# A change to a kernel

A Trainium2 kernel in raw Bass. Each change is traced through the code before it is run; then its result is given, and at the end why.

## The inputs

From the reference program:

~~~python
D_MODEL = 1024
BATCH = 1
SEQ = 1024
DEPTH = 1
HEAD_DIM = 64
N_HEADS = 8
N_KV_HEADS = 2
GQA_GROUP = N_HEADS // N_KV_HEADS
WINDOW = 128
BLOCK = 128
ROT_DIM = HEAD_DIM // 4
ROPE_THETA = 500000.0
ATTN_WIDTH = N_HEADS * HEAD_DIM
KV_WIDTH = N_KV_HEADS * HEAD_DIM
CHUNK = 128
G_GROUPS = 8
G_GROUP_DIM = 64
G_WIDTH = G_GROUPS * G_GROUP_DIM
Q_END = ATTN_WIDTH
K_END = Q_END + KV_WIDTH
V_END = K_END + KV_WIDTH
Z_END = V_END + 2 * G_WIDTH
GA_END = Z_END + D_MODEL
IN_COLS = GA_END + D_MODEL
N_GROUPS = 4
EXPERTS_PER_GROUP = 8
N_EXPERTS = N_GROUPS * EXPERTS_PER_GROUP
TOP_K = 2
D_EXPERT = 512
EPS = 1e-5
NEG_INF = -1e30
kernel_name = "hybrid_swa_sink_chunked_gmlp_hier_moe"
_drawn_inputs = setup_inputs
def setup_inputs(seed: int = 0) -> dict:
    key = jax.random.key(seed)
    ks = jax.random.split(key, 24)
    n = lambda k, shape, scale: jax.random.normal(k, shape, jnp.float32) * scale
    return {
        "x": n(ks[0], (BATCH, SEQ, D_MODEL), 1.0),
        "norm1_g": 1.0 + n(ks[1], (DEPTH, D_MODEL), 0.05),
        "w_in": n(ks[2], (DEPTH, D_MODEL, IN_COLS), D_MODEL ** -0.5),
        "attn_sinks": n(ks[3], (DEPTH, N_HEADS), 1.0),
        "gmlp_ln_g": 1.0 + n(ks[4], (DEPTH, G_WIDTH), 0.05),
        "gmlp_ln_b": n(ks[5], (DEPTH, G_WIDTH), 0.05),
        "gmlp_ws": n(ks[6], (DEPTH, G_GROUPS, CHUNK, CHUNK), CHUNK ** -0.5),
        "gmlp_bs": 1.0 + n(ks[7], (DEPTH, G_GROUPS, CHUNK), 0.1),
        "w_attn_branch": n(ks[8], (DEPTH, ATTN_WIDTH, D_MODEL), ATTN_WIDTH ** -0.5),
        "w_gmlp_branch": n(ks[9], (DEPTH, G_WIDTH, D_MODEL), G_WIDTH ** -0.5),
        "w_out": n(ks[10], (DEPTH, D_MODEL, D_MODEL), D_MODEL ** -0.5),
        "norm2_g": 1.0 + n(ks[11], (DEPTH, D_MODEL), 0.05),
        "router_group_w": n(ks[12], (DEPTH, D_MODEL, N_GROUPS), D_MODEL ** -0.5),
        "router_group_b": n(ks[13], (DEPTH, N_GROUPS), 0.01),
        "router_expert_w": n(ks[14], (DEPTH, D_MODEL, N_EXPERTS), D_MODEL ** -0.5),
        "router_expert_b": n(ks[15], (DEPTH, N_EXPERTS), 0.01),
        "expert_w_gate": n(ks[16], (DEPTH, N_EXPERTS, D_MODEL, D_EXPERT), D_MODEL ** -0.5),
        "expert_w_up": n(ks[17], (DEPTH, N_EXPERTS, D_MODEL, D_EXPERT), D_MODEL ** -0.5),
        "expert_w_down": n(ks[18], (DEPTH, N_EXPERTS, D_EXPERT, D_MODEL), D_EXPERT ** -0.5),
        "final_norm_g": 1.0 + n(ks[19], (D_MODEL,), 0.05),
    }
def setup_inputs(seed=0):
    import zlib
    import numpy as np
    out = dict(_drawn_inputs(seed))
    spreads = {}
    factors = {'attn_sinks': 6.922, 'router_group_b': 5.232, 'router_expert_b': 4.779}
    for name, (base, spread) in spreads.items():
        noise = np.random.default_rng([zlib.crc32(name.encode()), seed]).standard_normal(out[name].shape)
        drawn = base * np.exp(spread * noise) if base else spread * noise
        out[name] = __import__('jax').numpy.asarray(drawn.astype(out[name].dtype))
    for name, factor in factors.items():
        out[name] = (out[name] * factor).astype(out[name].dtype)
    return out
~~~

## The kernel

This version passes the check below. Parts that the changes do not touch are left out, as marked.

~~~python
from contextlib import ExitStack
import numpy as np
import concourse.bass as bass
from concourse import mybir
F32 = mybir.dt.float32
F32R = mybir.dt.float32r
BF16 = mybir.dt.bfloat16
I32 = mybir.dt.int32
ACT = mybir.ActivationFunctionType
ALU = mybir.AluOpType
AX_X = mybir.AxisListType.X
P = 128
SEQ = 1024
D = 1024
KT = D // P
TILES = SEQ // P
HEADS, KV_HEADS, HD = 8, 2, 64
PAIRS = HEADS // KV_HEADS
ROT = HD // 4
QKV = HEADS * HD + 2 * KV_HEADS * HD
GW = 512
GROUPS = 8
# ... lines 23 to 28 left out
NE = N_GRP * PER_GRP
F = 512
EPS = 1e-5
NEG = -1e30
# ... lines 33 to 38 stand in the diff
SLAB_A, SLAB_B, SLAB_C0, SLAB_C1, SLAB_E0, SLAB_E1, SLAB_O, SLAB_X = 0, 3, 7, 10, 13, 16, 19, 23
SLAB_TAIL = SLAB_X + 6 * NE - 2
SLAB_OVER = SLAB_TAIL + 2
C_ID, C_IOTA, C_TRI, C_COS, C_SIN = 0, 128, 256, 384, 512
C_REV32, C_REV4, C_IOTA32, C_P, C_TILE, C_J = 640, 672, 676, 708, 709, 717
C_END = C_J + MAX_OVER + 1
# ... lines 45 to 65 left out
    before = np.where(p[:, None] < p[None], 0, NEG)
# ... lines 67 to 72 left out
def wait(eng, sem, count):
    if type(count) is int and count <= 0:
        return
    eng.wait_ge(sem, count)
def wait_apart(eng, sem, count, carrier, more=()):
    apart = type(count) is not int
    if apart:
        eng.drain()
    for s, c in [(sem, count), *more]:
# ... lines 82 to 88 stand in the diff
    body(0, 1, False, False)
    for work in between[1:]:
        work()
# ... lines 92 to 97 stand in the diff
          w_gmlp_branch, w_out, norm2_g, router_group_w, router_group_b, router_expert_w,
          router_expert_b, expert_w_gate, expert_w_up, expert_w_down, final_norm_g, consts, masks,
          out, debug):
    def scratch(name, cols):
        if name in debug:
            return debug[name]
        return nc.dram_tensor(name, (SEQ, cols), F32, kind="Internal").ap()
    qkv_d = scratch("qkv_d", QKV)
    z_d = scratch("z_d", 2 * GW)
    ao_d = scratch("ao_d", HEADS * HD)
    g_d = scratch("g_d", GW)
    am_d = scratch("am_d", D)
    mixed_d = scratch("mixed_d", D)
    h2_d = scratch("h2_d", D)
    acc_d = scratch("acc_d", D)
    x_rows = x[0]
    out_rows = out[0]
# ... lines 115 to 118 left out
    slabs = [win[:, 0:4, 0:HALF], win[:, 4:8, 0:HALF], win[:, :, HALF:QKV]]
# ... lines 120 to 130 left out
    with ExitStack() as ctx:
# ... lines 132 to 135 left out
        def sem(name):
            return ctx.enter_context(nc.semaphore(name))
        raw = sb("raw", [P, RAW_SLOTS, SLAB])
# ... lines 139 to 145 left out
        arena = sb("arena", [P, 6144])
        con = sb("con", [P, C_END])
# ... lines 148 to 151 left out
        wsT = sb("wsT", [P, GROUPS, P])
# ... lines 153 to 155 left out
        g1 = sb("g1", [P, KT])
# ... lines 157 to 163 left out
        mhalf = sb("mhalf", [P, 1])
        epsc = sb("epsc", [P, 1])
        scrap = sb("scrap", [P, 1])
        scrap_a = sb("scrap_a", [P, 1])
        meansq = sb("meansq", [P, 2])
        rstd = sb("rstd", [P, TILES])
        hrstd = sb("hrstd", [P, TILES])
        rstd2 = sb("rstd2", [P, 2])
        lnst = sb("lnst", [P, 6])
        lnmv = sb("lnmv", [P, 2, 2])
        lnrs = sb("lnrs", [P, 2])
        ident = con[:, C_ID:C_ID + P]
        pX = ps("pX", [P, 2, HALF])
        pA = [ps("pA0", [P, 2, HALF]), ps("pA1", [P, 2, HALF])]
        p6 = ps("p6", [P, HALF])
        p7 = ps("p7", [P, HALF])
        def area(base, at, *shape):
            n = int(np.prod(shape))
            v = base[:, at:at + n]
            if len(shape) == 1:
                return v
            names = "abc"[:len(shape)]
            return v.rearrange(f"p ({' '.join(names)}) -> p {' '.join(names)}", **dict(zip(names, shape)))
        a_x = area(arena, 0, 2, D)
        a_junk = area(arena, 2048, 512).bitcast(BF16)
        a_rot = area(arena, 2560, 2, 160)
        a_qkv = area(arena, 2880, 2, QKV)
        m_in = area(arena, 4416, M_END)
        b_qT = area(arena, 0, PAIRS, P)
        b_kT = area(arena, 512, KV_HEADS, 2 * P)
# ... lines 194 to 226 stand in the diff
        e_grow = sb("e_grow", [P, 1], I32)
# ... lines 228 to 233 left out
        o_sel = sb("o_sel", [P, NE])
# ... lines 235 to 242 stand in the diff
            "x_turned", "xgt_done", "sq_done", "eps_done", "rstd_done"))
        tile_done, act_evac, dve_evac, rope_done = (sem(n) for n in ("tile_done", "act_evac", "dve_evac", "rope_done"))
        qkv_out = [sem("qkv_out0"), sem("qkv_out1")]
        qkv_in = [sem("qkv_in0"), sem("qkv_in1")]
        qk_turned, qT_done, kT_done, s_done, nmax_done, exp_done, p_turned, pT_done, pv_done, o_done = (sem(n) for n in (
            "qk_turned", "qT_done", "kT_done", "s_done", "nmax_done", "exp_done", "p_turned", "pT_done", "pv_done", "o_done"))
        sink_arg, sink_exp, zv_done, hrstd_done = sem("sink_arg"), sem("sink_exp"), sem("zv_done"), sem("hrstd_done")
        z_out = [sem("z_out0"), sem("z_out1")]
        ao_out = [sem("ao_out0"), sem("ao_out1")]
        src_in = [sem("src_in0"), sem("src_in1")]
        z_in = [sem("z_in0"), sem("z_in1")]
        am_in = [sem("am_in0"), sem("am_in1")]
        g_out = [sem("g_out0"), sem("g_out1")]
        gate_out = [sem("gate_out0"), sem("gate_out1")]
        src_turned, hi_src, lo_src = (sem(n) for n in ("src_turned", "hi_src", "lo_src"))
# ... lines 258 to 264 stand in the diff
        r_dve, r_act, r_pe, route_done = sem("r_dve"), sem("r_act"), sem("r_pe"), sem("route_done")
        pos_copied, hot_done, tab_done, tab_read, row_copied, xs_in, xs_turned, hi_xs, lo_xs = (sem(n) for n in (
            "pos_copied", "hot_done", "tab_done", "tab_read", "row_copied", "xs_in", "xs_turned", "hi_xs", "lo_xs"))
# ... lines 268 to 275 stand in the diff
        def expert_slab(e, j):
            if type(e) is int and e == 0:
                return SLAB_X + j, 0
            if type(e) is int and e == NE:
                return SLAB_TAIL + j - 4, 0
            return SLAB_X - 2 + j, e
        def over_slab(item, j):
            return SLAB_OVER + j, item
        def freed(base, times=0):
# ... lines 285 to 295 left out
        def rows(t):
            return bass.ds(t * P, P)
        def split_hi(act, base, times=0):
# ... lines 299 to 301 left out
        def split_lo(dve, base, times=0):
# ... lines 303 to 307 left out
        def slab_ready(pe, base, times=0):
# ... lines 309 to 319 left out
        def _(sp):
            def load(src, base, times=0):
                wait(sp, hi_conv, base + times * 6 - RAW_SLOTS + 1)
                wait(sp, lo_conv, base + times * 6 - RAW_SLOTS + 1)
                dst = raw[:, base % RAW_SLOTS, :].rearrange("p (k n) -> p k n", n=src.shape[-1])
                sp.dma_start(dst, src).then_inc(raw_in[base % RAW_SLOTS], 16)
# ... lines 326 to 341 stand in the diff
            n_over = sp.value_load(over_n[0:1, 0:1], min_val=0, max_val=MAX_OVER)
            with sp.Fori(0, MAX_OVER) as item:
                with sp.If(n_over > item):
                    e = sp.value_load(over_ei[0:1, bass.ds(item, 1)], min_val=0, max_val=NE - 1)
# ... lines 346 to 360 stand in the diff
            pool.dma_start(bs[:], gmlp_bs).then_inc(small_in, 16)
            pool.dma_start(sinks[:], attn_sinks.broadcast_to([P, HEADS])).then_inc(small_in, 16)
            pool.dma_start(router_w[:, :, 0:N_GRP], router_group_w[0].rearrange("(k p) n -> p k n", p=P)).then_inc(small_in, 16)
# ... lines 364 to 366 left out
            def inverse_root(src, eps_sem, eps_count, dst, done):
                nc.gpsimd.tensor_tensor(src, src, epsc[:], ALU.add).then_inc(eps_sem, 1)
                wait(pool, eps_sem, eps_count)
                nc.gpsimd.tensor_tensor(dst, src, mhalf[:], ALU.pow).then_inc(done, 1)
            def stage_a(pair, u, first, last):
# ... lines 372 to 479 stand in the diff
                nc.gpsimd.tensor_copy(e_pos[:], pos[:, bass.ds(m, 1), :].rearrange("p a i -> p (a i)")).then_inc(pos_copied, 1)
                wait_apart(pool, pos_copied, m + 1, carry)
# ... lines 482 to 522 left out
            with pool.Fori(0, MAX_OVER) as item:
                with pool.If(n_over > item):
                    one_hot(item + NE, [(over_pos, item + 1)])
                    gather(item + NE)
# ... lines 527 to 551 stand in the diff
                nc.scalar.activation(sth[:, 4 * h:4 * h + 4, :], xgt[:, 4 * h:4 * h + 4, rows(t_next)], ACT.Copy).then_inc(hi_half, 1)
            def square_a(t, u, pair):
                wait(act, x_in[u], 16 * pair + 16)
                wait(act, rstd_done, t - 1)
                wait(act, sq_done, t)
                nc.scalar.activation(a_junk, a_x[:, u, :], ACT.Square, scale=D ** -0.5,
                                     accum_out=meansq[:, u:u + 1]).then_inc(sq_done, 1)
# ... lines 559 to 565 left out
            def stage_a(pair, u, first, last):
                t = 2 * pair + u
                if not last:
                    square_a(t + 1, 1 - u, pair + u)
                    wait(act, xgt_done, t + 2)
                for h in range(2):
                    stage_half(0, 0 if last else t + 1, half_no(0, t + 1, h), h)
                wait(act, half_free, half_no(0, t, 1) + 1)
                wait(act, rstd_done, t + 1)
                wait(act, qkv_out[u], 16 * pair)
                scale = rstd[:, bass.ds(t, 1)]
                nc.scalar.activation(a_qkv[:, u, 0:512].rearrange("p (j m d) -> p m j d", m=2, d=HD),
                                     pA[u][:, 0, :].rearrange("p (m j d) -> p m j d", m=2, d=HD), ACT.Copy, scale=scale)
                nc.scalar.activation(a_qkv[:, u, 512:QKV], pA[u][:, 1, 0:256], ACT.Copy, scale=scale).then_inc(act_evac, 1)
# ... lines 580 to 613 left out
            for c_stage in range(4):
                gmlp = c_stage == 0
                base = 8 * c_stage
                half_stage = 2 + c_stage
                if gmlp:
# ... lines 619 to 625 stand in the diff
                    t = 2 * pair + u
                    wait(act, src_turned, base + t + 1)
                    nc.scalar.copy(bth[:, :, :].rearrange("p k t -> p (k t)"), pX[:, 0, :]).then_inc(hi_src, 1)
                    if gmlp and not last:
                        gelu(t + 1, 1 - u, pair + u)
                    if not (last and c_stage == 3):
                        for h in range(2):
                            stage_half(half_stage, 0 if last else t + 1, half_no(half_stage, t + 1, h), h)
                    wait(act, half_free, half_no(half_stage, t, 1) + 1)
# ... lines 635 to 642 stand in the diff
            def stage_mix(t, h):
                wait(act, mix_turned, 2 * t + h + 1)
# ... lines 645 to 654 left out
            def stage_o(pair, u, first, last):
                t = 2 * pair + u
                if not last:
                    stage_mix(t + 1, 0)
                if not first:
                    h2T(t - 1)
                if not last:
                    stage_mix(t + 1, 1)
                wait(act, x2_done, t + 1)
                wait(act, rstd2_done, t - 1)
                wait(act, sq2_done, t)
                nc.scalar.activation(junk, o_x2, ACT.Square, scale=D ** -0.5, accum_out=meansq[:, u:u + 1]).then_inc(sq2_done, 1)
# ... lines 667 to 721 left out
            with act.Fori(0, MAX_OVER) as item:
                with act.If(n_over > item):
                    stage_xs(item + NE, item)
                    for j in range(6):
                        split_hi(act, *over_slab(item, j))
# ... lines 727 to 739 stand in the diff
            V.memset(epsc[:], EPS)
            V.memset(mhalf[:], -0.5).then_inc(mh_set, 1)
# ... lines 742 to 746 left out
            def x_to_sbuf(t):
                wait(dve, x_turned, t + 1)
                V.tensor_tensor(xgt[:, :, rows(t)], pX[:, :, :].rearrange("p a (k t) -> p (a k) t", t=P),
                                g1[:].unsqueeze(2).broadcast_to([P, KT, P]), ALU.mult).then_inc(xgt_done, 1)
            def stage_half(t_next, n, h):
                wait(dve, hi_half, n + 1)
# ... lines 753 to 759 stand in the diff
# ... lines 760 to 770 left out
            def stage_a(pair, u, first, last):
                t = 2 * pair + u
                if not last:
                    x_to_sbuf(t + 1)
                    wait(dve, xgt_done, t + 2)
                for h in range(2):
                    stage_half(0 if last else t + 1, half_no(0, t + 1, h), h)
                wait(dve, act_evac, t + 1)
                heads = a_qkv[:, u, 0:640].rearrange("p (h d) -> p h d", d=HD)
                prod = a_rot[:, 0, :].rearrange("p (h d) -> p h d", d=ROT)
# ... lines 781 to 786 stand in the diff
                dve.drain()
                V.tensor_tensor(heads[:, :, 0:ROT], prod, turn, ALU.add).then_inc(rope_done, 1)
# ... lines 789 to 794 left out
            def stage_b(pair, u, first, last):
# ... lines 796 to 803 left out
                def maxima(j):
# ... lines 805 to 808 left out
                    V.scalar_tensor_tensor(out=nmax[:, 2 * j:2 * j + 2], in0=nmax[:, 2 * j:2 * j + 2], scalar=-(HD ** -0.5),
                                           in1=nsinks[:, 2 * j:2 * j + 2], op0=ALU.mult, op1=ALU.min).then_inc(nmax_done, 1)
# ... lines 811 to 816 stand in the diff
# ... lines 817 to 839 left out
            for c_stage in range(4):
                gmlp, adds = c_stage == 0, c_stage >= 2
                base = 8 * c_stage
# ... lines 843 to 853 stand in the diff
                    V.tensor_tensor(v, v, chan[:, 0, :], ALU.mult)
# ... lines 855 to 861 left out
                def stage_c(pair, u, first, last):
# ... lines 863 to 871 left out
                    if gmlp and not last:
# ... lines 873 to 883 stand in the diff
                    wait(dve, act_evac, 2 * TILES + base + t + 1)
                    gated = V.scalar_tensor_tensor(out=c_out[:, u, :], in0=c_out[:, u, :], scalar=1.0, in1=pA[u][:, 1, :],
                                                   op0=ALU.add, op1=ALU.mult)
# ... lines 887 to 893 stand in the diff
# ... lines 894 to 906 left out
            def stage_o(pair, u, first, last):
                t = 2 * pair + u
                if not last:
# ... lines 910 to 918 stand in the diff
                wait(dve, rstd2_done, t + 1)
                wait(dve, h2_out, 16 * t)
                wait(dve, h2_turned, t)
                V.scalar_tensor_tensor(out=o_h2, in0=o_x2, scalar=rstd2[:, u:u + 1],
                                       in1=chan[:, :, :].rearrange("p a n -> p (a n)"),
                                       op0=ALU.mult, op1=ALU.mult).then_inc(h2_done, 1)
# ... lines 925 to 1060 left out
            with dve.Fori(3, NE - 2) as e:
                step(e)
# ... lines 1063 to 1070 stand in the diff
                    V.tensor_tensor(picked, route[:, 0:NE, :, :].rearrange("p e i c -> p (i c) e"),
                                    o_sel[:].unsqueeze(1).broadcast_to([P, TILES * 5, NE]), ALU.mult)
# ... lines 1073 to 1085 left out
                        split_lo(dve, *over_slab(item, j))
# ... lines 1087 to 1100 stand in the diff
            def turn_x(t, u, pair):
                wait(pe, x_in[u], 16 * pair + 16)
# ... lines 1103 to 1214 left out
            for c_stage in range(4):
# ... lines 1216 to 1223 left out
                def stage_c(pair, u, first, last):
# ... lines 1225 to 1227 left out
                    for h in range(2):
# ... lines 1229 to 1233 left out
                        if h == 0:
# ... lines 1235 to 1241 stand in the diff
                    if gmlp:
                        wait(pe, ln_done, t + 1)
# ... lines 1244 to 1250 stand in the diff
                    wait(pe, lo_src, base + t + 1)
# ... lines 1252 to 1393 left out
def kernel(**inputs):
# ... lines 1395 to 1402 left out
    for name, a in given:
        arrays[f"in_{name}_dram"] = a
        args.append(nc.dram_tensor(f"in_{name}_dram", a.shape, mybir.dt.from_np(a.dtype), kind="ExternalInput").ap())
    args.append(nc.dram_tensor("out_0_dram", (1, SEQ, D), F32, kind="ExternalOutput").ap())
# ... lines 1407 to 1410 left out
~~~

## The check

Each version is built for the chip and then run in the instruction-level simulator with its race detector on. The run must end, and the outputs must be finite and agree with the reference within bounds. A version can fail by a data race, a semaphore race, a deadlock, NaN or inf, wrong values, a read of memory that it has not written, or a refusal by the build. The simulator fills memory that was never written with NaN and refuses most reads of bytes that still belong to an earlier tile.

## Change 1, to the kernel above

~~~diff
--- before.py
+++ after.py
@@ -33,6 +33,7 @@
 HALF = 512
 SLAB = 2048
 RAW_SLOTS, SPLIT_SLOTS = 3, 6
+PARTS = 4
 MAX_OVER = 2 * SEQ // P - 1
 ITEMS = NE + MAX_OVER
 FAR = 4096
@@ -82,7 +83,7 @@
         wait(eng, s, c)
     if apart:
         carrier()
-def over_tiles(eng, body, between=()):
+def over_tiles(eng, body, between=(), before_last=None):
     body(0, 0, True, False)
     for work in between[:1]:
         work()
@@ -92,6 +93,8 @@
     with eng.Fori(1, TILES // 2 - 1) as pair:
         body(pair, 0, False, False)
         body(pair, 1, False, False)
+    if before_last:
+        before_last()
     body(TILES // 2 - 1, 0, False, False)
     body(TILES // 2 - 1, 1, False, True)
 def build(nc, x, norm1_g, w_in, attn_sinks, gmlp_ln_g, gmlp_ln_b, gmlp_ws, gmlp_bs, w_attn_branch,
@@ -194,33 +197,33 @@
         b_p = area(arena, 1024, 2, 512)
         b_pT = area(arena, 2048, 2, 512)
         b_z = area(arena, 3072, 2, GW)
-        b_o = area(arena, 4096, GW // 2)
         b_qkv = area(arena, 4608, 2, QKV)
         b_v = sb("b_v", [P, 2, P])
         b_out = sb("b_out", [P, HEADS * HD])
-        c_z = area(arena, 0, 2, 2 * GW)
-        c_src = area(arena, 2048, 2, HALF)
-        c_out = area(arena, 3072, 2, HALF)
-        o_mix = area(arena, 4096, 2, D)
-        o_x = area(arena, 0, D)
-        o_x2 = area(arena, 1024, D)
-        o_h2 = area(arena, 2048, D)
-        o_h2T = area(arena, 3072, KT, P)
-        f_x = a_x
-        f_y = area(arena, 2048, 2, D)
+        c_src = [area(arena, 4608, HALF), area(arena, 1024, HALF)]
+        c_z = [area(arena, 5120, 2 * GW), area(arena, 0, 2 * GW)]
+        c_out = area(arena, 1536, 2, HALF)
+        c_g = area(arena, 2560, 2, GW)
+        o_mix = area(arena, 2560, 2, D)
+        o_x = area(arena, 0, 2, D)
+        o_x2 = area(arena, 5120, D)
         late = xgt[:, :, :].rearrange("p k t -> p (k t)")
+        o_h2T = area(late, 1024, KT, P)
+        o_h2 = area(late, 2048, D)
         e_xs = area(late, 0, D)
         e_y = area(late, 1024, D)
         e_hid = area(late, 2048, F)
         e_sil = area(late, 2560, F)
         gf = area(late, 3072, D)
         e_hot = area(late, 4096, 512).bitcast(BF16).rearrange("p (i s) -> p i s", i=TILES)
-        route = area(arena, 5120, ITEMS * TILES * 5 // 2).bitcast(BF16).rearrange("p (m i c) -> p m i c", m=ITEMS, i=TILES)
+        route = area(arena, 0, ITEMS * TILES * 5 // 2).bitcast(BF16).rearrange("p (m i c) -> p m i c", m=ITEMS, i=TILES)
         pos = area(late, 4608, ITEMS, TILES)
         logits = area(late, 4992, TILES, N_GRP + NE)
         junk = area(late, 5280, 512).bitcast(BF16)
         r = [area(late, 5792 + 256 * n, TILES, NE) for n in range(8)]
         small = area(late, 7840, 16, TILES)
+        f_x = [raw[:, n, :].rearrange("p (i n) -> p i n", n=D) for n in range(RAW_SLOTS)]
+        f_x.append(area(arena, 4096, 2, D))
         e_ws = sb("e_ws", [P, ITEMS])
         e_row = sb("e_row", [P, ITEMS], I32)
         e_tab = sb("e_tab", [P, 5])
@@ -235,8 +238,8 @@
         raw_in = [sem(f"raw_in{n}") for n in range(RAW_SLOTS)]
         hi_conv, lo_conv, slab_free = sem("hi_conv"), sem("lo_conv"), sem("slab_free")
         hi_half, lo_half, half_free = sem("hi_half"), sem("lo_half"), sem("half_free")
-        con_in, mask_in, ws_in, small_in, chan_in, g2_in, gf_in = (sem(n) for n in (
-            "con_in", "mask_in", "ws_in", "small_in", "chan_in", "g2_in", "gf_in"))
+        con_in, g1_in, mask_in, ws_in, small_in, chan_in, g2_in, gf_in = (sem(n) for n in (
+            "con_in", "g1_in", "mask_in", "ws_in", "small_in", "chan_in", "g2_in", "gf_in"))
         setup_done, ws_turned, ws_kept, mh_set = sem("setup_done"), sem("ws_turned"), sem("ws_kept"), sem("mh_set")
         x_in = [sem("x_in0"), sem("x_in1")]
         x_turned, xgt_done, sq_done, eps_done, rstd_done = (sem(n) for n in (
@@ -258,7 +261,7 @@
         gelu_done, ln_stat, ln_eps, ln_rstd, ln_done, mix_done, g_done = (sem(n) for n in (
             "gelu_done", "ln_stat", "ln_eps", "ln_rstd", "ln_done", "mix_done", "g_done"))
         mix_in = [sem("mix_in0"), sem("mix_in1")]
-        ox_in = sem("ox_in")
+        ox_in = [sem("ox_in0"), sem("ox_in1")]
         mix_turned, x2_done, sq2_done, eps2_done, rstd2_done, h2_done, h2_turned, h2T_done, log_done, log_read = (sem(n) for n in (
             "mix_turned", "x2_done", "sq2_done", "eps2_done", "rstd2_done", "h2_done", "h2_turned", "h2T_done", "log_done", "log_read"))
         acc_out, h2_out = sem("acc_out"), sem("h2_out")
@@ -268,8 +271,7 @@
         sil_done, hid_done, hid_turned, hi_hid, lo_hid, y_done, srow_copied, y_out = (sem(n) for n in (
             "sil_done", "hid_done", "hid_turned", "hi_hid", "lo_hid", "y_done", "srow_copied", "y_out"))
         over_pos = sem("over_pos")
-        f_in = [sem("f_in0"), sem("f_in1")]
-        f_out = [sem("f_out0"), sem("f_out1")]
+        f_in, f_out, moe_done = [sem(f"f_in{n}") for n in range(PARTS)], sem("f_out"), sem("moe_done")
         f_sq, f_eps, f_rstd, f_norm = sem("f_sq"), sem("f_eps"), sem("f_rstd"), sem("f_norm")
         def half_no(stage, t, h):
             return 16 * stage + 2 * t + h
@@ -326,16 +328,123 @@
             def expert(w, e, j):
                 rows_ = SLAB // w.shape[-1] * P
                 return w[0, bass.ds(e, 1), j * rows_:(j + 1) * rows_, :].rearrange("a (k p) n -> p (a k) n", p=P)
-            for n in range(SLAB_X):
-                load(slabs[n], n)
-            def gate_up(e):
-                for j in range(4):
-                    load(expert((expert_w_gate, expert_w_up)[j // 2], e, j % 2), *expert_slab(e, j))
-            gate_up(0)
-            with sp.Fori(1, NE) as e:
-                gate_up(e)
-                for j in range(2):
-                    load(expert(expert_w_down, e - 1, j), *expert_slab(e, 4 + j))
+            def load_slabs(*numbers):
+                for n in numbers:
+                    if n < SLAB_X:
+                        load(slabs[n], n)
+                    else:
+                        e, j = (0, n - SLAB_X) if n < SLAB_X + 4 else (1, n - SLAB_X - 4)
+                        load(expert((expert_w_gate, expert_w_up)[j // 2], e, j % 2), n)
+            def ahead(t):
+                return not (type(t) is int and t > TILES - 3)
+            sp.dma_start(a_x[:, 0, :], x_rows[0:P, :]).then_inc(x_in[0], 16)
+            load_slabs(0, 1, 2)
+            sp.dma_start(a_x[:, 1, :], x_rows[P:2 * P, :]).then_inc(x_in[1], 16)
+            load_slabs(3, 4, 5)
+            def load_qkv(t, u, count):
+                wait(sp, qkv_out[u], count)
+                sp.dma_start(b_qkv[:, u, :], qkv_d[rows(t), :]).then_inc(qkv_in[u], 16)
+            def stage_a(pair, u, first, last):
+                t = 2 * pair + u
+                if ahead(t):
+                    wait(sp, x_turned, t + 1)
+                    wait(sp, sq_done, t + 1)
+                    sp.dma_start(a_x[:, u, :], x_rows[rows(t + 2), :]).then_inc(x_in[u], 16)
+                wait(sp, rope_done, t + 1)
+                sp.dma_start(qkv_d[rows(t), :], a_qkv[:, u, :]).then_inc(qkv_out[u], 16)
+            def prepare_b():
+                load_slabs(6, 7, 8)
+                sp.wait_ge(setup_done, 1)
+                load_qkv(0, 0, 16)
+                load_qkv(1, 1, 16)
+            over_tiles(sp, stage_a, before_last=prepare_b)
+            def load_src(c_stage, t, u, pair):
+                if c_stage >= 2:
+                    wait(sp, g_out[u], 16 * pair + 16)
+                else:
+                    wait(sp, ao_out[u], 16 * pair + 16)
+                sp.dma_start(c_src[u], (g_d if c_stage >= 2 else ao_d)[rows(t), :]).then_inc(src_in[u], 16)
+            def load_z(t, u, pair):
+                wait(sp, z_out[u], 16 * pair + 16)
+                sp.dma_start(c_z[u], z_d[rows(t), :]).then_inc(z_in[u], 16)
+            def load_sum(c_stage, t, u, pair):
+                wait(sp, gate_out[u], 64 * (c_stage - 2) + 16 * pair + 16)
+                col = (c_stage - 2) * HALF
+                sp.dma_start(c_z[u][:, 0:HALF], am_d[rows(t), col:col + HALF]).then_inc(am_in[u], 16)
+            def stage_b(pair, u, first, last):
+                t = 2 * pair + u
+                if ahead(t):
+                    wait(sp, kT_done, t + 1)
+                    load_qkv(t + 2, u, 16 * pair + 32)
+                if last:
+                    sp.wait_ge(kT_done, TILES)
+                    load_src(0, 0, 0, 0)
+                    load_z(0, 0, 0)
+                wait(sp, act_evac, TILES + t + 1)
+                sp.dma_start(z_d[rows(t), :], b_z[:, :, :].rearrange("p a n -> p (a n)")).then_inc(z_out[u], 16)
+                if last:
+                    sp.wait_ge(p_turned, 4 * TILES)
+                    load_src(0, 1, 1, 0)
+                    load_z(1, 1, 0)
+                wait(sp, o_done, t + 1)
+                sp.dma_start(ao_d[rows(t), :], b_out[:]).then_inc(ao_out[u], 16)
+            over_tiles(sp, stage_b, before_last=lambda: load_slabs(9, 10, 11))
+            def load_mix(t, u):
+                sp.dma_start(o_mix[:, u, :], mixed_d[rows(t), :]).then_inc(mix_in[u], 16)
+            for c_stage in range(4):
+                gmlp, adds, col = c_stage == 0, c_stage >= 2, (c_stage % 2) * HALF
+                base = 8 * c_stage
+                dst_d = mixed_d if adds else am_d
+                def stage_c(pair, u, first, last):
+                    t = 2 * pair + u
+                    if ahead(t):
+                        wait(sp, src_turned, base + t + 1)
+                        load_src(c_stage, t + 2, u, pair + 1)
+                    elif c_stage < 3:
+                        wait(sp, src_turned, base + t + 1)
+                        load_src(c_stage + 1, u, u, 0)
+                    else:
+                        wait(sp, gate_out[u], 64 * 3 + 16)
+                        load_mix(u, u)
+                    if gmlp:
+                        wait(sp, g_done, t + 1)
+                        sp.dma_start(g_d[rows(t), :], c_g[:, u, :]).then_inc(g_out[u], 16)
+                        if ahead(t):
+                            load_z(t + 2, u, pair + 1)
+                    wait(sp, dve_evac, base + t + 1)
+                    sp.dma_start(dst_d[rows(t), col:col + HALF], c_out[:, u, :]).then_inc(gate_out[u], 16)
+                    if adds and ahead(t):
+                        load_sum(c_stage, t + 2, u, pair + 1)
+                    if not ahead(t) and c_stage in (1, 2):
+                        load_sum(c_stage + 1, u, u, 0)
+                n0 = (12, 16, 19, 22)[c_stage]
+                over_tiles(sp, stage_c, [lambda: load_slabs(12)] if gmlp else [],
+                           before_last=lambda: load_slabs(*((13, 14, 15) if gmlp else (n0, n0 + 1, n0 + 2))))
+            def load_ox(t, u):
+                sp.dma_start(o_x[:, u, :], x_rows[rows(t), :]).then_inc(ox_in[u], 16)
+            load_ox(0, 0)
+            for u in range(2):
+                sp.wait_ge(gate_out[u], 16 * 16)
+            load_ox(1, 1)
+            def stage_o(pair, u, first, last):
+                t = 2 * pair + u
+                if ahead(t):
+                    wait(sp, mix_turned, 2 * t + 2)
+                    load_mix(t + 2, u)
+                wait(sp, x2_done, t + 1)
+                sp.dma_start(acc_d[rows(t), :], o_x2).then_inc(acc_out, 16)
+                if ahead(t):
+                    load_ox(t + 2, u)
+                wait(sp, h2_done, t + 1)
+                sp.dma_start(h2_d[rows(t), :], o_h2).then_inc(h2_out, 16)
+            over_tiles(sp, stage_o, before_last=lambda: load_slabs(25, 26, 27))
+            def expert_step(e, slabs_of):
+                for j in slabs_of:
+                    w = (expert_w_gate, expert_w_up, expert_w_down)[j // 2]
+                    load(expert(w, e - 1 if j > 3 else e, j % 2), *expert_slab(e, j))
+            expert_step(1, range(1, 6))
+            with sp.Fori(2, NE) as e:
+                expert_step(e, range(6))
             for j in range(2):
                 load(expert(expert_w_down, NE - 1, j), *expert_slab(NE, 4 + j))
             sp.wait_ge(route_done, 1)
@@ -346,15 +455,20 @@
                     for j in range(6):
                         w = (expert_w_gate, expert_w_up, expert_w_down)[j // 2]
                         load(expert(w, e, j % 2), *over_slab(item, j))
-            sp.nop()
+            two = TILES // PARTS
+            def part_rows(d, n):
+                return d[n * two * P:(n + 1) * two * P, :].rearrange("(i p) n -> p i n", p=P)
+            sp.wait_ge(moe_done, 1)
+            for n in range(PARTS):
+                sp.dma_start(f_x[n], part_rows(acc_d, n)).then_inc(f_in[n], 16)
+            for n in range(PARTS):
+                sp.wait_ge(f_norm, (n + 1) * two)
+                sp.dma_start(part_rows(out_rows, n), f_x[n]).then_inc(f_out, 16)
+            sp.wait_ge(f_out, 16 * PARTS)
         @block.gpsimd
         def _(pool):
             def carry():
                 nc.gpsimd.tensor_tensor(scrap[:], mhalf[:], mhalf[:], ALU.add)
-            pool.dma_start(a_x[:, 0, :], x_rows[0:P, :]).then_inc(x_in[0], 16)
-            pool.dma_start(con[:], consts).then_inc(con_in, 16)
-            pool.dma_start(g1[:], norm1_g).then_inc(small_in, 16)
-            pool.dma_start(a_x[:, 1, :], x_rows[P:2 * P, :]).then_inc(x_in[1], 16)
             pool.dma_start(m_in, masks).then_inc(mask_in, 16)
             pool.dma_start(chan[:].rearrange("p a n -> p (a n)").rearrange("p (g q) -> p g q", q=P),
                            gmlp_ws[0].rearrange("g q p -> q g p")).then_inc(ws_in, 16)
@@ -372,108 +486,23 @@
                 t = 2 * pair + u
                 wait_apart(pool, sq_done, t + 1, carry)
                 inverse_root(meansq[:, u:u + 1], eps_done, t + 1, rstd[:, bass.ds(t, 1)], rstd_done)
-                if not (type(t) is int and t > TILES - 3):
-                    wait_apart(pool, x_turned, t + 1, carry)
-                    pool.dma_start(a_x[:, u, :], x_rows[rows((t + 2)), :]).then_inc(x_in[u], 16)
-                wait_apart(pool, rope_done, t + 1, carry)
-                pool.dma_start(qkv_d[rows(t), :], a_qkv[:, u, :]).then_inc(qkv_out[u], 16)
             pool.wait_ge(mh_set, 1)
             over_tiles(pool, stage_a)
             pool.wait_ge(ws_turned, 1)
             for n, v in enumerate((gmlp_ln_g, gmlp_ln_b)):
                 pool.dma_start(chan[:, n, :], v.broadcast_to([P, GW])).then_inc(chan_in, 16)
-            def load_qkv(t, u, count):
-                wait_apart(pool, qkv_out[u], count, carry)
-                pool.dma_start(b_qkv[:, u, :], qkv_d[rows(t), :]).then_inc(qkv_in[u], 16)
-            pool.wait_ge(setup_done, 1)
-            load_qkv(0, 0, 16)
-            load_qkv(1, 1, 16)
-            def stage_b(pair, u, first, last):
+            def ln_root(pair, u, first, last):
                 t = 2 * pair + u
-                if not (type(t) is int and t > TILES - 3):
-                    wait_apart(pool, kT_done, t + 1, carry)
-                    load_qkv(t + 2, u, 16 * pair + 32)
-                wait_apart(pool, act_evac, TILES + t + 1, carry)
-                pool.dma_start(z_d[rows(t), :], b_z[:, :, :].rearrange("p a n -> p (a n)")).then_inc(z_out[u], 16)
-                wait_apart(pool, o_done, t + 1, carry)
-                pool.dma_start(ao_d[rows(t), :], b_out[:]).then_inc(ao_out[u], 16)
-            over_tiles(pool, stage_b)
-            for c_stage in range(4):
-                gmlp, col = c_stage == 0, (c_stage % 2) * HALF
-                adds = c_stage >= 2
-                base = 8 * c_stage
-                src_d = g_d if adds else ao_d
-                ready = g_out if adds else ao_out
-                dst_d = mixed_d if adds else am_d
-                cols = slice(col, col + HALF)
-                def load_src(t, u, pair):
-                    wait_apart(pool, ready[u], 16 * (TILES // 2) if adds or not gmlp else 16 * pair + 16, carry)
-                    pool.dma_start(c_src[:, u, :], src_d[rows(t), :]).then_inc(src_in[u], 16)
-                def load_extra(t, u, pair):
-                    if gmlp:
-                        wait_apart(pool, z_out[u], 16 * pair + 16, carry)
-                        pool.dma_start(c_z[:, u, :], z_d[rows(t), :]).then_inc(z_in[u], 16)
-                    if adds:
-                        wait(pool, gate_out[u], 64 * (c_stage - 1))
-                        pool.dma_start(c_z[:, u, 0:HALF], am_d[rows(t), cols]).then_inc(am_in[u], 16)
-                if c_stage == 0:
-                    pool.wait_ge(o_done, TILES)
-                    pool.wait_ge(z_out[0], 64)
-                    pool.wait_ge(z_out[1], 64)
-                else:
-                    wait(pool, src_turned, base)
-                    wait(pool, dve_evac, base)
-                for u in range(2):
-                    load_src(u, u, 0)
-                    load_extra(u, u, 0)
-                def ln_root(t, u):
-                    wait_apart(pool, ln_stat, t + 1, carry)
-                    inverse_root(lnmv[:, u, 1:2], ln_eps, t + 1, lnrs[:, u:u + 1], ln_rstd)
-                if gmlp:
-                    ln_root(0, 0)
-                def stage_c(pair, u, first, last):
-                    t = 2 * pair + u
-                    more = not (type(t) is int and t > TILES - 3)
-                    if gmlp and not last:
-                        ln_root(t + 1, 1 - u)
-                    if more:
-                        wait_apart(pool, src_turned, base + t + 1, carry)
-                        load_src(t + 2, u, pair + 1)
-                    if gmlp:
-                        wait_apart(pool, g_done, t + 1, carry)
-                        pool.dma_start(g_d[rows(t), :], c_z[:, u, 0:GW]).then_inc(g_out[u], 16)
-                        if more:
-                            wait_apart(pool, g_out[u], 16 * pair + 16, carry)
-                            load_extra(t + 2, u, pair + 1)
-                    wait_apart(pool, dve_evac, base + t + 1, carry)
-                    pool.dma_start(dst_d[rows(t), cols], c_out[:, u, :]).then_inc(gate_out[u], 16)
-                    if adds and more:
-                        load_extra(t + 2, u, pair + 1)
-                over_tiles(pool, stage_c)
-            def load_mix(t, u):
-                pool.dma_start(o_mix[:, u, :], mixed_d[rows(t), :]).then_inc(mix_in[u], 16)
-            def load_ox(t):
-                pool.dma_start(o_x, x_rows[rows(t), :]).then_inc(ox_in, 16)
+                wait_apart(pool, ln_stat, t + 1, carry)
+                inverse_root(lnmv[:, u, 1:2], ln_eps, t + 1, lnrs[:, u:u + 1], ln_rstd)
+            over_tiles(pool, ln_root)
+            pool.wait_ge(ln_done, TILES)
             pool.dma_start(chan[:].rearrange("p a n -> p (a n)"), norm2_g.broadcast_to([P, D])).then_inc(g2_in, 16)
-            load_ox(0)
-            for u in range(2):
-                pool.wait_ge(gate_out[u], 16 * 16)
-            load_mix(0, 0)
-            load_mix(1, 1)
-            def stage_o(pair, u, first, last):
+            def norm2_root(pair, u, first, last):
                 t = 2 * pair + u
-                if not (type(t) is int and t > TILES - 3):
-                    wait_apart(pool, mix_turned, 2 * t + 2, carry)
-                    load_mix(t + 2, u)
-                wait_apart(pool, x2_done, t + 1, carry)
-                pool.dma_start(acc_d[rows(t), :], o_x2).then_inc(acc_out, 16)
-                if not last:
-                    load_ox(t + 1)
                 wait_apart(pool, sq2_done, t + 1, carry)
                 inverse_root(meansq[:, u:u + 1], eps2_done, t + 1, rstd2[:, u:u + 1], rstd2_done)
-                wait_apart(pool, h2_done, t + 1, carry)
-                pool.dma_start(h2_d[rows(t), :], o_h2).then_inc(h2_out, 16)
-            over_tiles(pool, stage_o)
+            over_tiles(pool, norm2_root)
             pool.dma_start(gf, final_norm_g.rearrange("(a n) -> a n", a=1).broadcast_to([P, D])).then_inc(gf_in, 16)
             def one_hot(m, more=()):
                 wait_apart(pool, tab_done, m, carry, more)
@@ -527,25 +556,19 @@
                     scatter(item + NE)
                     wait_apart(pool, y_out, (item + NE + 1) * 16, carry)
             pool.wait_ge(y_out, 16 * NE)
-            def load_f(t, u):
-                pool.dma_start(f_x[:, u, :], acc_d[rows(t), :]).then_inc(f_in[u], 16)
-            load_f(0, 0)
-            load_f(1, 1)
-            def stage_f(pair, u, first, last):
-                t = 2 * pair + u
-                wait_apart(pool, f_sq, t + 1, carry)
-                inverse_root(meansq[:, u:u + 1], f_eps, t + 1, rstd2[:, u:u + 1], f_rstd)
-                wait_apart(pool, f_norm, t + 1, carry)
-                pool.dma_start(out_rows[rows(t), :], f_y[:, u, :]).then_inc(f_out[u], 16)
-                if not (type(t) is int and t > TILES - 3):
-                    load_f(t + 2, u)
-            over_tiles(pool, stage_f)
-            pool.wait_ge(f_out[0], 64)
-            pool.wait_ge(f_out[1], 64)
+            nc.gpsimd.tensor_tensor(scrap[:], mhalf[:], mhalf[:], ALU.add).then_inc(moe_done, 1)
+            for n in range(PARTS):
+                pool.wait_ge(f_sq, 2 * n + 2)
+                cols = slice(2 * n, 2 * n + 2)
+                nc.gpsimd.tensor_tensor(rstd[:, cols], rstd[:, cols], epsc[:].broadcast_to([P, 2]), ALU.add).then_inc(f_eps, 1)
+                pool.wait_ge(f_eps, n + 1)
+                nc.gpsimd.tensor_tensor(hrstd[:, cols], rstd[:, cols], mhalf[:].broadcast_to([P, 2]), ALU.pow).then_inc(f_rstd, 1)
         @block.scalar
         def _(act):
             def carry():
                 nc.scalar.activation(scrap_a[:], epsc[:], ACT.Copy)
+            act.dma_start(con[:], consts).then_inc(con_in, 16)
+            act.dma_start(g1[:], norm1_g).then_inc(g1_in, 16)
             act.wait_ge(mh_set, 1)
             def stage_half(stage, t_next, n, h):
                 wait(act, half_free, n - 1)
@@ -619,7 +642,7 @@
                     split_hi(act, 9)
                 def gelu(t, u, pair):
                     wait(act, z_in[u], 16 * pair + 16)
-                    nc.scalar.activation(c_z[:, u, :], c_z[:, u, :], ACT.Gelu_apprx_tanh).then_inc(gelu_done, 1)
+                    nc.scalar.activation(c_z[u], c_z[u], ACT.Gelu_apprx_tanh).then_inc(gelu_done, 1)
                 if gmlp:
                     gelu(0, 0, 0)
                 def stage_c(pair, u, first, last):
@@ -635,8 +658,6 @@
                     wait(act, gate_out[u], 64 * c_stage + 16 * pair)
                     if first and gmlp:
                         act.wait_ge(hrstd_done, 1)
-                        act.wait_ge(z_out[0], 64)
-                        act.wait_ge(z_out[1], 64)
                     nc.scalar.activation(c_out[:, u, :], pA[u][:, 0, :], ACT.Tanh, scale=hrstd[:, bass.ds(t, 1)]).then_inc(act_evac, 1)
                 n0 = (SLAB_C0, SLAB_C1, SLAB_E0, SLAB_E1)[c_stage] + 3
                 over_tiles(act, stage_c, [lambda n=n: split_hi(act, n) for n in (n0, n0 + 1, n0 + 2)])
@@ -727,13 +748,10 @@
                     silu(item + NE, item)
                     stage_hid(item + NE, item)
                     scaled_y(item + NE, item)
-            def stage_f(pair, u, first, last):
-                t = 2 * pair + u
-                wait(act, f_in[u], 16 * pair + 16)
-                wait(act, f_rstd, t - 1)
+            for t in range(TILES):
+                act.wait_ge(f_in[t // 2], 16)
                 wait(act, f_sq, t)
-                nc.scalar.activation(junk, f_x[:, u, :], ACT.Square, scale=D ** -0.5, accum_out=meansq[:, u:u + 1]).then_inc(f_sq, 1)
-            over_tiles(act, stage_f)
+                nc.scalar.activation(junk, f_x[t // 2][:, t % 2, :], ACT.Square, scale=D ** -0.5, accum_out=rstd[:, t:t + 1]).then_inc(f_sq, 1)
         @block.vector
         def _(dve):
             V = nc.vector
@@ -753,7 +771,8 @@
                 wait(dve, half_free, n - 1)
                 V.tensor_sub(stl[:, 4 * h:4 * h + 4, :], xgt[:, 4 * h:4 * h + 4, rows(t_next)],
                              sth[:, 4 * h:4 * h + 4, :].bitcast(F32)).then_inc(lo_half, 1)
-            dve.wait_ge(small_in, 16 * 7)
+            dve.wait_ge(small_in, 16 * 6)
+            dve.wait_ge(g1_in, 16)
             V.tensor_scalar(nsinks[:], sinks[:], -1.0, None, ALU.mult)
             x_to_sbuf(0)
             split_lo(dve, 0)
@@ -781,6 +800,7 @@
                 turn = a_rot[:, 1, :].rearrange("p (h d) -> p h d", d=ROT)
                 def table(c0, lo, n):
                     return con[:, bass.ds(t * ROT + c0 + lo, n)].unsqueeze(1).broadcast_to([P, 10, n])
+                wait(dve, rope_done, t)
                 V.tensor_tensor(prod, heads[:, :, 0:ROT], table(C_COS, 0, ROT), ALU.mult)
                 V.tensor_tensor(turn[:, :, 0:8], heads[:, :, 8:16], table(C_SIN, 0, 8), ALU.mult)
                 V.tensor_tensor(turn[:, :, 8:16], heads[:, :, 0:8], table(C_SIN, 8, 8), ALU.mult)
@@ -811,6 +831,8 @@
                 def keep_pT(j):
                     wait(dve, p_turned, 4 * t + j + 1)
                     wait(dve, pv_done, 4 * t + j - 1)
+                    if first and j == 1:
+                        dve.wait_ge(qkv_out[0], 64)
                     V.tensor_copy(b_pT[:, j % 2, :], (p6, p7)[j % 2][:]).then_inc(pT_done, 1)
                 maxima(0)
                 maxima(1)
@@ -843,11 +865,11 @@
                 half_stage = 2 + c_stage
                 def ln_stats(t, u):
                     wait(dve, gelu_done, t + 1)
-                    V.bn_stats(lnst[:], c_z[:, u, GW:2 * GW])
+                    V.bn_stats(lnst[:], c_z[u][:, GW:2 * GW])
                     dve.drain()
                     V.bn_aggr(lnmv[:, u, :], lnst[:]).then_inc(ln_stat, 1)
                 def ln_apply(t, u):
-                    v = c_z[:, u, GW:2 * GW]
+                    v = c_z[u][:, GW:2 * GW]
                     wait(dve, ln_rstd, t + 1)
                     V.tensor_scalar(v, v, lnmv[:, u, 0:1], lnrs[:, u:u + 1], ALU.subtract, ALU.mult)
                     dve.drain()
@@ -873,11 +895,15 @@
                         ln_apply(t + 1, 1 - u)
                     if gmlp:
                         wait(dve, mix_done, t + 1)
-                        v = c_z[:, u, GW:2 * GW]
+                        v = c_z[u][:, GW:2 * GW]
                         V.tensor_tensor(v.rearrange("p (g d) -> p g d", g=GROUPS), p6[:].rearrange("p (g d) -> p g d", g=GROUPS),
                                         bs[:].unsqueeze(2).broadcast_to([P, GROUPS, GW // GROUPS]), ALU.add)
                         dve.drain()
-                        V.tensor_tensor(c_z[:, u, 0:GW], c_z[:, u, 0:GW], v, ALU.mult).then_inc(g_done, 1)
+                        if first:
+                            dve.wait_ge(z_out[0], 64)
+                            dve.wait_ge(z_out[1], 64)
+                        wait(dve, g_out[u], 16 * pair)
+                        V.tensor_tensor(c_g[:, u, :], c_z[u][:, 0:GW], v, ALU.mult).then_inc(g_done, 1)
                     if staged:
                         stage_half(0 if last else t + 1, half_no(half_stage, t + 1, 1), 1)
                     wait(dve, tile_done, base + t + 1)
@@ -887,7 +913,7 @@
                     if adds:
                         dve.drain()
                         wait(dve, am_in[u], 64 * (c_stage - 2) + 16 * pair + 16)
-                        gated = V.tensor_tensor(c_out[:, u, :], c_out[:, u, :], c_z[:, u, 0:HALF], ALU.add)
+                        gated = V.tensor_tensor(c_out[:, u, :], c_out[:, u, :], c_z[u][:, 0:HALF], ALU.add)
                     gated.then_inc(dve_evac, 1)
                 n0 = (SLAB_C0, SLAB_C1, SLAB_E0, SLAB_E1)[c_stage] + 3
                 over_tiles(dve, stage_c, [lambda n=n: split_lo(dve, n) for n in (n0, n0 + 1, n0 + 2)])
@@ -910,9 +936,9 @@
                     stage_mix(t + 1, 0)
                     stage_mix(t + 1, 1)
                 wait(dve, half_free, half_no(6, t, 1) + 1)
-                wait(dve, ox_in, 16 * t + 16)
+                wait(dve, ox_in[u], 16 * pair + 16)
                 wait(dve, acc_out, 16 * t)
-                V.tensor_tensor(o_x2, pA[u][:, :, :].rearrange("p a n -> p (a n)"), o_x, ALU.add).then_inc(x2_done, 1)
+                V.tensor_tensor(o_x2, pA[u][:, :, :].rearrange("p a n -> p (a n)"), o_x[:, u, :], ALU.add).then_inc(x2_done, 1)
                 if not first:
                     keep_logits(t - 1)
                 wait(dve, x2_done, t + 1)
@@ -1063,8 +1089,8 @@
             for e in range(NE - 2, NE + 1):
                 step(e)
             n_over = dve.value_load(over_n[0:1, 0:1], min_val=0, max_val=MAX_OVER)
-            picked = area(arena, 0, TILES * 5, NE)
-            ppicked = area(arena, 1280, TILES, NE)
+            picked = area(arena, 1024, TILES * 5, NE)
+            ppicked = area(arena, 2304, TILES, NE)
             with dve.Fori(0, MAX_OVER) as item:
                 with dve.If(n_over > item):
                     then(V.tensor_scalar(o_sel[:], con[:, C_IOTA32:C_IOTA32 + NE], over_e[:, bass.ds(item, 1)], None, ALU.is_equal))
@@ -1087,14 +1113,10 @@
                     hidden(item + NE, item)
                     stage_hid(item + NE, item)
             dve.wait_ge(gf_in, 16)
-            def stage_f(pair, u, first, last):
-                t = 2 * pair + u
-                wait(dve, f_in[u], 16 * pair + 16)
-                wait(dve, f_rstd, t + 1)
-                wait(dve, f_out[u], 16 * pair)
-                V.scalar_tensor_tensor(out=f_y[:, u, :], in0=f_x[:, u, :], scalar=rstd2[:, u:u + 1], in1=gf,
+            for t in range(TILES):
+                dve.wait_ge(f_rstd, t // 2 + 1)
+                V.scalar_tensor_tensor(out=f_x[t // 2][:, t % 2, :], in0=f_x[t // 2][:, t % 2, :], scalar=hrstd[:, t:t + 1], in1=gf,
                                        op0=ALU.mult, op1=ALU.mult).then_inc(f_norm, 1)
-            over_tiles(dve, stage_f)
         @block.tensor
         def _(pe):
             T = nc.tensor
@@ -1235,7 +1257,7 @@
                             wait(pe, src_in[u], 64 * c_stage + 16 * pair + 16)
                             wait(pe, lo_src, base + t)
                             for k in range(4):
-                                last_ = T.transpose(pX[:, 0, k * P:(k + 1) * P], c_src[:, u, k * P:(k + 1) * P], ident)
+                                last_ = T.transpose(pX[:, 0, k * P:(k + 1) * P], c_src[u][:, k * P:(k + 1) * P], ident)
                             last_.then_inc(src_turned, 1)
                     if last:
                         pe.drain().then_inc(slab_free, 2)
@@ -1244,7 +1266,7 @@
                         wait(pe, g_done, t)
                         for g in range(GROUPS):
                             lo = g * (GW // GROUPS)
-                            last_ = T.matmul(p6[:, lo:lo + 64], wsT[:, g, :], c_z[:, u, GW + lo:GW + lo + 64], start=True, stop=True)
+                            last_ = T.matmul(p6[:, lo:lo + 64], wsT[:, g, :], c_z[u][:, GW + lo:GW + lo + 64], start=True, stop=True)
                         last_.then_inc(mix_done, 1)
                     slab_ready(pe, slab0 + 2)
                     wait(pe, hi_src, base + t + 1)
~~~

### Trace

1. Hunks, in order.
- `PARTS = 4`; `over_tiles` gains `before_last`, run before tile 6.
- The arena is re-laid: `c_src`, `c_z`, `c_out`, `c_g`, `o_mix`, `o_x`, `o_x2`. `o_h2` and `o_h2T` go to `late`, `route` to arena 0, `f_x` to `raw` plus arena 4096.
- Semaphores: `g1_in`, two `ox_in`, four `f_in`, one `f_out`, `moe_done`.
- SP takes over the activation loads and stores, interleaved with slab loads; Pool keeps roots, constants and routing.
- Act loads `con` and `g1`. The final norm goes by four parts, in place.
- DVE: `small_in` 16*6, new waits on `rope_done`, `qkv_out[0]`, `z_out`, `g_out`; `picked` moves to 1024. PE only follows the renamed views.

2. Does slab numbering survive? `load_slabs` covers 0-2, 3-5, 6-8, 9-11, 12, 13-15, 16-18, 19-21, 22-24, 25-27. Numbers 23-26 are gate/up of expert 0; 27 is slab 0 of expert 1. Then `expert_step(1, range(1, 6))` gives base 21+j, times 1: 28 to 32, with j=4,5 reading expert 0's down weights. `Fori(2, NE)` continues. The sequence equals the old one and slot n%3 agrees.

3. Can a slab load stall SP ahead of a store that others need? Load n waits for n-2 conversions. Loads 3-5 need slabs 0-2, whose x tiles were issued earlier. Load 12 comes after C0's first body and needs ten; slab 9 is split before C0 (`split_hi(act, 9)`). Loads 13-15 need slabs 10-12, which Act's `n0 = SLAB_C0 + 3` list splits after bodies 0 and 1, well before SP reaches tile 6. Loads 16-18 need 13-15, loads 19-21 need 16-18, loads 22-24 need 19-21: each is split early in the matching stage.
For B, load 11 needs slab 8; for O, load 27 needs slab 24. Those splits are in left-out lines. A split only after the stage would block tile 7 on SP's missing store. Slabs 7, 8 and 23, 24 use split slots already free in B and O, and slab 9 alone is printed before C0, so the printed numbering fits; the lines themselves are unseen.

4. Stage A. At t=0 SP waits `x_turned` 1 and `sq_done` 1 before loading x tile 2 into slot 0; both readers of the slot are covered. At t=5 it loads tile 7. `prepare_b` waits `setup_done`, whose setter is left out. At tiles 6 and 7 `a_qkv` needs `qkv_out[u]` 48, from stores of tiles 0 to 5. No cycle there.
Are those counts unambiguous? Evacuation waits `16 * pair` before refilling, so stores on one semaphore are serial and count 16 means tile 0.

5. Prefetched `b_qkv` is 4608..6144; `a_qkv` is 2880..4416. They do not overlap. Tile 6's store can still be reading 2880..3648 when B starts. `b_pT[1]` is 2560..3072, and DVE's `dve.wait_ge(qkv_out[0], 64)` at j==1 closes it. `b_z` 3072..4096 overlaps both slots of `a_qkv`; Act's write of it is left out, so any guard there is unseen.

6. B to C. In the last body SP waits `kT_done` 8, then loads `c_src[0]` 4608..5120 and `c_z[0]` 5120..6144, old `b_qkv`; steady state refills `b_qkv` on the same count. After `p_turned` 32 it loads `c_src[1]` 1024..1536 (old `b_p`) and `c_z[1]` 0..1024 (old `b_qT`, `b_kT`). The score matmuls precede the exponentials that feed those transposes, and the Trainium skill says matmuls complete in program order. DRAM sides wait `ao_out` and `z_out` at 16. Tile 7's own stores follow in the same body, so nothing is starved.

7. C0. `c_g` 2560..3584 lies over `b_pT[1]` and `b_z`. DVE waits both `z_out` at 64 on the first tile, and PE's mix output is later than its B reads. `c_out` 1536..2560 no longer meets `b_z`, so Act's dropped `z_out` waits leave nothing open. For tile 2, DVE waits `g_out[0]` 16 before rewriting `c_g[0]`. SP refills `c_z[u]` only after `g_done` t+1, which is after the mix and the product. Act's `gelu` of t+1 needs the z load that SP issues in body t-1, after `g_done` t: no cycle.

8. C1 to E1 counts. Each stage gives four `src_in` per u: two-stage crossover at tiles 6, 7 plus pairs 1-3, agreeing with `64 * c_stage + 16 * pair + 16`. Sums: at C1's tile 6 `load_sum(2,0,0,0)` waits `gate_out` 16, the first store of `am_d` columns 0..511; in stage 2 tile 0 requests tile 2 at 32. Stage 3's first request waits 80, C1's first store. `am_in` totals four per stage. Each overwrite of `c_z[u]` follows `dve_evac` of its reader.

9. O. `load_mix(u, u)` waits 208: three full stages plus this tile's second half. Its target 2560..4608 covers `c_g`, whose stores SP waited to 64 in `load_src`, pair 3. `load_ox(0,0)` overwrites `c_z[1]` after `dve_evac` 32. `load_ox(1,1)` overwrites `c_src[1]` and `c_out[0]` after both `gate_out` reach 256. `o_x2` at 5120 is written by DVE after its own last read of `c_z[0]`, with its wait on `half_free` between the two. A tile's refill of `o_x[u]` follows `x2_done`. `o_h2` and `o_h2T` lie in `xgt` after its last half has been staged.

10. Pool reloads `chan` at `ln_done` 8, after the last layer-norm use. `small_in` loses only `g1`, hence 6; another waiter at 7 would be in left-out lines. `g1` and `con` are loaded by Act before any wait.

11. Routing. `route` is 47*40/2 = 940 words, 0..940; `picked` 1024..2304; `ppicked` to 2560. The last DMA loads there, `o_x`, were consumed by DVE. `o_h2` at `late` 2048 meets `e_hid`, which follows a gather of `h2_d`; that gather's wait is left out.

12. Tail. `moe_done` is set after `y_out`, at the end of the expert chain, so `raw` is free. Each `f_x[n]` is [128, 2, 1024], 2048 words, equal to a raw slot. Act accumulates into `rstd[:, t]`; Pool waits `f_sq` 2n+2, adds, waits `f_eps` n+1, and writes `hrstd`. DVE waits `f_rstd` t//2+1, scales in place, and SP waits `f_norm` 2, 4, 6, 8. `f_out` 64 is the full sum of four DMAs, so partial counts do not matter. Pool touches only SBUF.

13. Weighing. No printed line gives a fault. The riskiest new access is `b_pT[1]` over tile 6's pending store, closed by `dve.wait_ge(qkv_out[0], 64)`; `b_z` beside it rests on an unseen line. Residual risks rank as deadlock from slab placement in B or O, then a race on `b_z`. The forecast is a pass.

Verdict before the run: it passes the check (chance of passing: 80 in 100).

### Result

The version passed the check.

## Why change 1 passed

A near version failed with a data race:

~~~text
RaceCondition: Single-core race (core 0)
WRITE(arena) without proper synchronization with prior op READ(arena) that updates qkv_out0 to 64, but this WRITE only waited on qkv_out0 >= 48. The prior op is SDMA packets on HWDGE queue of SP (qSPDynamicHW) engines 0,1,2,3,4,5,6,7,8,9,10,11,12,13,14,15 (#25 on engine 0).
Prior Instruction I-140 :  SP DMACopy wait:S[rope_done]>=7 out=[dt.float32@qkv_d_set+589824:[[768, 128], [1, 768]]] in=[dt.float32@arena_set+2880:[[6144, 128], [1, 768]]] queue=qSPDynamicHW mode=Copy oob_is_err=True cce_op=AluOpType.bypass single_packet=False ant_dge_precooked=True  update:S[qkv_out0]+=16
[cut]
~~~

From that version to this one:

~~~diff
--- before.py
+++ after.py
@@ -832,4 +832,6 @@
                     wait(dve, p_turned, 4 * t + j + 1)
                     wait(dve, pv_done, 4 * t + j - 1)
+                    if first and j == 1:
+                        dve.wait_ge(qkv_out[0], 64)
                     V.tensor_copy(b_pT[:, j % 2, :], (p6, p7)[j % 2][:]).then_inc(pT_done, 1)
                 maxima(0)
~~~

The weakest place is the handover from stage A to stage B. `prepare_b` runs before tile 6, so SP issues `load_qkv(0, 0, 16)` ahead of tile 6's store. That store reads `a_qkv[:, 0, :]`, words 2880 to 3648. `b_pT[:, 1, :]` covers 2560 to 3072, so 192 words are shared, and without the new wait B's first `keep_pT(1)` needs nothing that follows the store.

The line that holds is `dve.wait_ge(qkv_out[0], 64)`, at `first and j == 1`. Without it the near version failed: a WRITE(arena) knew only `qkv_out0 >= 48`, while I-140, the store from `arena_set+2880` with `wait:S[rope_done]>=7`, raises the count to 64. The 48 fits Act's `wait(act, qkv_out[u], 16 * pair)` for tile 6. The message as printed does not name the writer; `keep_pT(1)` is likely, since that wait is the only difference.

The earlier kernel had the same overlap. There Pool issued both stores of tiles 6 and 7 before the loads of tiles 0 and 1 on one queue. The Trainium skill's DMA page says a later descriptor's completion means the earlier one on that engine and queue has finished reading, which likely protected it. The prefetch reverses that order. The deciding rule, from the message, is that a compute engine's write must wait for the count the pending read brings, or for something else that shows that read finished, such as the completion of a later load on the same engines and queue.

On a chip. No chip run of this version is shown, and a pass in the simulator leaves that open.

The trace in hindsight. The forecast was right. Step 5 decided it: it set tile 6's pending read of 2880..3648 against `b_pT[1]` at 2560..3072 and closed it with the `qkv_out[0]` wait to 64, the very line the near version lacks. 

Step 3 rested on left-out split lines for slabs 8 and 24, and step 5 on the unseen write of `b_z`; the pass settles both doubts for the simulator. Steps 10 and 11 likewise leaned on unseen waits. Step 5 did not say why the earlier kernel needed no such wait.

To carry over. When a change issues the next stage's loads ahead of the last stores of the stage before, check each first write of the new stage that overlaps a store's source, and find the wait for that store's full count, or something else that orders the write after that store's read.
